# A change to a kernel

A Trainium2 kernel in raw Bass for eight cores. Each change is traced through the code before it is run; then its result is given, and at the end why.

## The inputs

From the reference program:

~~~python
D_MODEL = 1024
BATCH = 32
SEQ = 2048
DEPTH = 1
HEAD_DIM = 64
N_HEADS = D_MODEL // HEAD_DIM
N_HEADS_NA = N_HEADS // 2
N_HEADS_DIL = N_HEADS - N_HEADS_NA
GRID_W = 64
NA_ROWS_MAX = 8
NA_COLS = 16
DIL_PAIRS = ((128, 1), (512, 4), (2048, 16))
ROPE_THETA = 10000.0
N_GROUPS = 4
EXPERTS_PER_GROUP = 8
N_EXPERTS = N_GROUPS * EXPERTS_PER_GROUP
TOP_K_IN_GROUP = 2
D_EXPERT = 512
PLE_DIM = 256
EPS = 1e-6
NEG = -1e30
kernel_name = "hybrid_na_dilated_hiermoe_encoder"
def setup_inputs(seed: int = 0) -> dict:
    key = jax.random.key(seed)
    ks = jax.random.split(key, 23)
    f32 = jnp.float32
    D = D_MODEL
    na_w = N_HEADS_NA * HEAD_DIM
    dil_w = N_HEADS_DIL * HEAD_DIM
    def nrm(k, shape, sc):
        return sc * jax.random.normal(k, shape, f32)
    def gain(k, shape):
        return 1.0 + 0.05 * jax.random.normal(k, shape, f32)
    return {
        "x": nrm(ks[0], (BATCH, SEQ, D), 1.0),
        "p": nrm(ks[1], (DEPTH, BATCH, SEQ, PLE_DIM), 1.0),
        "g_attn": gain(ks[2], (DEPTH, D)),
        "w_qkv": nrm(ks[3], (DEPTH, D, 3 * D), D ** -0.5),
        "q_norm_na": gain(ks[4], (DEPTH, HEAD_DIM)),
        "k_norm_na": gain(ks[5], (DEPTH, HEAD_DIM)),
        "rpb_na": nrm(ks[6], (DEPTH, N_HEADS_NA, 2 * NA_ROWS_MAX - 1, 2 * NA_COLS - 1), 0.5),
        "q_norm_dil": gain(ks[7], (DEPTH, HEAD_DIM)),
        "k_norm_dil": gain(ks[8], (DEPTH, HEAD_DIM)),
        "g_out_na": gain(ks[9], (DEPTH, na_w)),
        "g_out_dil": gain(ks[10], (DEPTH, dil_w)),
        "w_o": nrm(ks[11], (DEPTH, D, D), D ** -0.5),
        "g_ffn": gain(ks[12], (DEPTH, D)),
        "w_router_group": nrm(ks[13], (DEPTH, D, N_GROUPS), D ** -0.5),
        "b_router_group": nrm(ks[14], (DEPTH, N_GROUPS), 0.01),
        "w_router_expert": nrm(ks[15], (DEPTH, N_GROUPS, D, EXPERTS_PER_GROUP), D ** -0.5),
        "b_router_expert": nrm(ks[16], (DEPTH, N_GROUPS, EXPERTS_PER_GROUP), 0.01),
        "w_exp_gate": nrm(ks[17], (DEPTH, N_EXPERTS, D, D_EXPERT), D ** -0.5),
        "w_exp_up": nrm(ks[18], (DEPTH, N_EXPERTS, D, D_EXPERT), D ** -0.5),
        "w_exp_down": nrm(ks[19], (DEPTH, N_EXPERTS, D_EXPERT, D), D_EXPERT ** -0.5),
        "g_ple": gain(ks[20], (DEPTH, D)),
        "w_ple_gate": nrm(ks[21], (DEPTH, D, D), D ** -0.5),
        "w_ple_proj": nrm(ks[22], (DEPTH, PLE_DIM, D), PLE_DIM ** -0.5),
    }
~~~

## The kernel

This version passes the check below. Parts that the changes do not touch are left out, as marked.

~~~python
import contextlib
import heapq
import numpy as np
import concourse.bass as bass
import concourse.mybir as mybir
from concourse.bass_utils import run_bass_kernel_spmd
F32 = mybir.dt.float32
BF16 = mybir.dt.bfloat16
U8 = mybir.dt.uint8
U32 = mybir.dt.uint32
ALU = mybir.AluOpType
AF = mybir.ActivationFunctionType
AX = mybir.AxisListType
S = 2048
D = 1024
NCORES = 8
EPS = 1e-6
NE = 32
# ... lines 19 to 38 left out
        self.alloc = alloc
# ... lines 40 to 58 left out
        self.count = 0
# ... lines 60 to 63 left out
        self.buf = Buf(name, excl=True)
        self.buf.tile = self
# ... lines 66 to 74 left out
        self.psall = psall
# ... lines 76 to 86 left out
class Op:
    __slots__ = ("alts", "deps", "is_dma", "dsem", "nbytes", "prio", "idx", "eng", "fns", "start", "fin", "need_inc",
                 "sem", "val", "succ", "nd", "ts", "te", "first_of", "last_of", "ready", "know", "grp")
# ... lines 90 to 106 left out
class Prog:
    ENGS = ("pe", "act", "dve", "pool", "sp")
    def __init__(self, nc):
        self.nc = nc
        self.E = {"pe": nc.tensor, "act": nc.scalar, "dve": nc.vector, "pool": nc.gpsimd, "sp": nc.sync}
# ... lines 112 to 195 left out
    def schedule(self, rate=285e3, lat=1.9):
# ... lines 197 to 219 left out
        left = len(ops)
# ... lines 221 to 233 left out
        while left:
# ... lines 235 to 274 left out
            for a in o.alts:
                ready[a[0]].remove(o)
                if a[0] == e:
                    al = a
# ... lines 279 to 305 left out
    def emit(self, stack, final):
# ... lines 307 to 329 left out
        for e in self.ENGS:
            for k in range(ep[e] + 1):
                handles[(e, k)] = stack.enter_context(nc.semaphore(f"s_{e}_{k}"))
        for s in self.dsems:
            if s.count:
                s.handle = stack.enter_context(nc.semaphore(f"d_{s.name}"))
# ... lines 336 to 368 left out
        for s in final:
            if s.count:
                self.E["sp"].wait_ge(s.handle, s.count)
        self.nwait = nwait
class Arena:
# ... lines 374 to 376 left out
        self.P = P
        self.top = 0
        self.peak = 0
    def alloc(self, shape, dtype, name="", bufs=1):
        isz = 2 if dtype == BF16 else 4
        n = int(np.prod(shape))
        size = (n * isz + 31) // 32 * 32
        off = self.top
        self.top += size
        self.peak = max(self.peak, self.top)
        assert self.top <= self.n, f"SBUF arena overflow at {name}: {self.top} > {self.n}"
        ap = self.t[:, off:off + n * isz].bitcast(dtype)
        if len(shape) == 2:
            ap = ap.rearrange("p (a b) -> p a b", a=shape[0])
        elif len(shape) == 3:
            ap = ap.rearrange("p (a b c) -> p a b c", a=shape[0], b=shape[1])
        al = self.P.alloc_reg(name, off, off + size)
        if bufs == 1:
            return ap, Buf(name, al)
        return ap, [Buf(f"{name}{i}", al) for i in range(bufs)]
# ... lines 397 to 430 left out
def _na_bias(rpb):
# ... lines 432 to 436 left out
    for R in range(4):
        kind = _na_kind(R)
        for blks, n, ms in _na_groups(R):
            vals = np.empty((8, 128, n), np.float32)
            for (I, J, r0, nr, c0, nc_, off) in blks:
# ... lines 442 to 446 left out
                ci = np.clip(kc - c + 15, 0, 30)
# ... lines 448 to 499 left out
def _rope_tables():
    half = 32
    inv = np.float32(10000.0) ** (-(np.arange(half, dtype=np.float32) / np.float32(half)))
    ang = np.arange(S, dtype=np.float32)[:, None] * inv[None, :].astype(np.float32)
# ... lines 504 to 507 left out
def _ck_layout():
    o = 0
    for n, w in (("ident", 128), ("wr", 288), ("brow", 36), ("gA", 8), ("gO", 8), ("gP", 8), ("gF", 8), ("m01", 1),
                 ("m2", 1), ("mneg", 1), ("pcol", 1), ("mhalf", 1), ("desc4", 4), ("desc32", 32), ("iota", NV), ("iotab", 128)):
# ... lines 512 to 515 left out
_CT = {"G4": (0, 512), "sel": (512, 64), "perm": (576, 128), "tri": (704, 128)}
_CT_N = 832
def _const_tables(inp):
# ... lines 519 to 525 left out
    wcat = np.concatenate([f("w_router_group")[0]] + [f("w_router_expert")[0][g] for g in range(4)], axis=1)
# ... lines 527 to 536 left out
    put("pcol", p[:, None])
    put("mhalf", -0.5)
    put("desc4", 4 - np.arange(4)[None, :])
    put("desc32", 32 - np.arange(32)[None, :])
    put("iota", np.arange(NV)[None, :])
    put("iotab", np.arange(128)[None, :])
    ct = np.zeros((128, _CT_N), np.float32)
    for gi, (qn, kn) in enumerate((("q_norm_na", "k_norm_na"), ("q_norm_dil", "k_norm_dil"))):
        for t, n in enumerate((qn, kn)):
            g = f(n).reshape(64)
            for h in range(2):
                for st in range(3):
                    rows = p[row == 4 * st + 2 * t + h]
                    c0 = (2 * gi + t) * 128 + 64 * h
                    ct[rows[:, None], c0 + np.arange(64)[None, :]] = g[None, :]
    for t in range(2):
        for h in range(2):
            for st in range(3):
                ct[64 * h:64 * h + 64, 512 + 32 * t + 4 * st + 2 * t + h] = 1.0
# ... lines 556 to 562 left out
def build_program(nseq=4, NT=7):
    nc = bass.Bass("TRN2", target_bir_lowering=False)
    def din(name, shape):
        return nc.dram_tensor(name, list(shape), F32, kind="ExternalInput").ap()
    def dscr(name, shape, dt):
        return nc.dram_tensor(name, list(shape), dt).ap()
    NCK = 16 * nseq
    NTOK = S * nseq
    x = din("x", [nseq, S, D])
    pin = din("p", [nseq, S, 256])
    w_qkv = din("w_qkv", [D, 3 * D])
    w_o = din("w_o", [D, D])
    w_eg = din("w_eg", [NE, D, 512])
    w_eu = din("w_eu", [NE, D, 512])
    w_ed = din("w_ed", [NE, 512, D])
    w_pg = din("w_pg", [D, D])
    w_pp = din("w_pp", [256, D])
    g_ffn = din("g_ffn", [1, D])
    c_keep = din("c_keep", [128, _CK_N])
    c_tmp = din("c_tmp", [128, _CT_N])
    c_bias = din("c_bias", [4, 128, _NA_TOT])
    c_mask = din("c_mask", [128, _MK_TOT])
    c_cos = din("c_cos", [128, S])
    c_sin = din("c_sin", [128, S])
    out = nc.dram_tensor("out", [nseq, S, D], F32, kind="ExternalOutput").ap()
    wqk_d = dscr("wqk_d", [8, 128, 2048], BF16)
    wv_d = dscr("wv_d", [128, 8, D], BF16)
    wo_d = dscr("wo_d", [128, 8, D], BF16)
    wpg_d = dscr("wpg_d", [128, 8, D], BF16)
    eb_d = dscr("eb_d", [4, 128, _NA_TOT], BF16)
    vna_d = [dscr(f"vna_d{i}", [S, 768], BF16) for i in range(2)]
    vdl_d = [dscr(f"vdl_d{i}", [4, S, 192], BF16) for i in range(2)]
    x1_d = dscr("x1_d", [NTOK, D], F32)
    h2_d = dscr("h2_d", [NTOK, D], BF16)
    NYR = NE * MR + NT * 128
    tab_d = dscr("tab_d", [128 * NV, 1], U32)
    y_d = dscr("y_d", [NYR, D], F32)
    wx_d = [dscr(f"wx_d{i}", [NE * 128, 4096], BF16) for i in range(3)]
    P = Prog(nc)
    P.tiles = []
    stack = contextlib.ExitStack()
# ... lines 604 to 609 stand in the diff
    def ptile(pool, name=""):
        t = pool.tile(name)
        P.tiles.append(t)
        return t
    DP = "dve"
    FS, FO = 70.0, 0.0
    def d_act(n, small=0.15):
        return small + 0.00084 * n
    def d_dve(n, slow=False):
        return 0.14 + (0.00107 if slow else 0.00055) * n
    def d_pool(n):
        return 0.12 + 0.0021 * n
    def pe(fns, dur, r, w, prio=None):
        return P.op([("pe", dur, fns)], r, w, prio=prio)
    def V(tile, lo=0, hi=None, pat=None, bf=False, rows=None, **kw):
        def f():
            a = tile.ap()
            if bf:
                a = a.bitcast(BF16)
            a = a[:, lo:hi] if rows is None else a[rows, lo:hi]
            return a.rearrange(pat, **kw) if pat else a
        return f
    def trs(t, src, n, idn, bf):
        def one(k):
            o = V(t, k * 128, (k + 1) * 128, bf=bf)
            return lambda e: e.transpose(o(), src(k), idn)
        return [one(k) for k in range(n)]
    def mm(o, l, rh, st, sp):
        return lambda e: e.matmul(o() if callable(o) else o, lhsT=l, rhs=rh, start=st, stop=sp, skip_group_check=True)
    def act(o, i, func, r, w, n, prio=None, **kw):
        return P.op([("act", d_act(n), [lambda e: e.activation(out=R_(o), in_=R_(i), func=func, **kw)])], r, w,
# ... lines 641 to 643 left out
    def tt(o, a, b, opx, r, w, n, slow=True, eng="dve", prio=None):
        f = [lambda e: e.tensor_tensor(out=R_(o), in0=R_(a), in1=R_(b), op=opx)]
        alts = []
        if "dve" in eng:
            alts.append(("dve", d_dve(n, slow), f))
        if "pool" in eng:
            alts.append(("pool", d_pool(n), f))
        return P.op(alts, r, w, prio=prio)
    def square(o, a, r, w, n):
        return P.op([("dve", d_dve(n), [lambda e: e.tensor_tensor(out=o, in0=a, in1=a, op=ALU.mult)]),
                     ("act", d_act(n), [lambda e: e.activation(out=o, in_=a, func=AF.Square)])], r, w)
    def ts(o, a, s1, s2, op0, op1, r, w, n, slow=True, eng="dve", prio=None):
        if s2 is None:
            f = [lambda e: e.tensor_scalar(out=R_(o), in0=R_(a), scalar1=s1, scalar2=None, op0=op0)]
        else:
            f = [lambda e: e.tensor_scalar(out=R_(o), in0=R_(a), scalar1=s1, scalar2=s2, op0=op0, op1=op1)]
        alts = []
        if "dve" in eng:
            alts.append(("dve", d_dve(n, slow), f))
        if "pool" in eng:
            alts.append(("pool", 0.12 + 0.001 * n, f))
        return P.op(alts, r, w, prio=prio)
    def stt(o, a, sc, b, op0, op1, r, w, n, prio=None):
        return P.op([("dve", 0.14 + 0.00118 * n, [lambda e: e.scalar_tensor_tensor(
            out=R_(o), in0=R_(a), scalar=sc, in1=R_(b), op0=op0, op1=op1)])], r, w, prio=prio)
    def cp(o, i, r, w, n, eng="act dve", slow=True, prio=None):
        alts = []
        if "dve" in eng:
            alts.append(("dve", d_dve(n, slow), [lambda e: e.tensor_copy(out=R_(o), in_=R_(i))]))
        if "act" in eng:
            alts.append(("act", d_act(n), [lambda e: e.copy(out=R_(o), in_=R_(i))]))
        if "pool" in eng:
            alts.append(("pool", 0.12 + 0.001 * n, [lambda e: e.tensor_copy(out=R_(o), in_=R_(i))]))
        return P.op(alts, r, w, prio=prio)
    def red(o, i, opx, r, w, n, prio=None):
        return P.op([("dve", d_dve(n, True), [lambda e: e.tensor_reduce(out=R_(o), in_=R_(i), axis=AX.X, op=opx)])],
                    r, w, prio=prio)
    def recip(o, i, r, w, n, prio=None):
        return P.op([("dve", 0.07 + 0.0066 * n, [lambda e: e.reciprocal(out=R_(o), in_=R_(i))])], r, w, prio=prio)
    def gsem(b):
        if b.gsem is None:
            b.gsem = P.sem("g_" + b.name)
        return b.gsem
    def load(o, i, r, w, nbytes, eng="sp", prio=None, after=(), pw=()):
        b = (list(w) + list(pw))[0]
        if eng == "pool":
            lsem = gsem(b)
        else:
            if b.lsem is None:
                b.lsem = P.sem("l_" + b.name)
            lsem = b.lsem
        return P.op([(eng, 0.07 if eng == "sp" else 0.95, [lambda e: e.dma_start(out=o, in_=i)])], r, w, pw,
                    dma=lsem, nbytes=nbytes, prio=prio, after=after)
    def store(o, i, src, pw, nbytes, eng="sp", prio=None):
        if src.ssem is None:
            src.ssem = P.sem("s_" + src.name)
        return P.op([(eng, 0.07, [lambda e: e.dma_start(out=o, in_=i)])], [src], [], pw, dma=src.ssem, nbytes=nbytes,
                    prio=prio)
    def gather(o, src, ix, r, w, nbytes, prio=None):
        return P.op([("pool", 1.25, [lambda e: e.indirect_dma_start(
            out=o, out_offset=None, in_=src, in_offset=bass.IndirectOffsetOnAxis(ap=ix, axis=0))])], r, w,
            dma=gsem(w[0]), nbytes=nbytes, prio=prio)
    ck, bCK = ar.alloc([_CK_N], F32, "ck")
    def C(n):
        o, w = _CK[n]
        return ck[:, o:o + w]
    ident_f = C("ident")
    Wr = C("wr").rearrange("p (k j) -> p k j", j=36)
    ident_b, bIb = ar.alloc([128], BF16, "identb")
    perm_b, bPerm = ar.alloc([128], BF16, "permb")
    tri_b, bTri = ar.alloc([128], BF16, "trib")
    ones_b, bOnes = ar.alloc([128], BF16, "onesb")
    sel_b, bSel = ar.alloc([64], BF16, "selb")
# ... lines 717 to 724 stand in the diff
    Tix, bTix = ar.alloc([NV], U32, "tix")
    Ttl, bTtl = ar.alloc([NT], U32, "ttl")
    Wia, bWia = ar.alloc([NT], U32, "wia")
    six = [ar.alloc([NCK], U32, f"six{k}") for k in range(2)]
    rs_t = [[ar.alloc([16], F32, f"rs{i}_{j}") for j in range(2)] for i in range(2)]
    sm, bSm = ar.alloc([64], F32, "sm", bufs=16)
    persist = ar.top
    dW = {n: Buf(n) for n in [f"wqk{i}" for i in range(8)] + ["wv", "wo", "wpg", "h2d", "yd", "tab"]}
    for i in range(3):
        dW[f"wx{i}"] = Buf(f"wx{i}")
    bEBd = [Buf(f"ebd{i}") for i in range(4)]
    bX1d = [Buf(f"x1d{i}") for i in range(NCK)]
    xT, bXT = ar.alloc([8, S], BF16, "xT", bufs=16)
    oT_lo = ar.top
    oT = ar.t[:, oT_lo:oT_lo + 8 * S * 2].bitcast(BF16).rearrange("p (a b) -> p a b", a=8)
    bOT = []
    for i in range(8):
        bOT += ar.alloc([S], BF16, f"oT{i}", bufs=4)[1]
    csT, bCS = ar.alloc([2, S], BF16, "cs", bufs=2)
    mk, bMk = ar.alloc([_MK_TOT], BF16, "mask")
    wo_lo = ar.top
    EBk = [ar.alloc([2, _NA_LEN[k]], BF16, f"eb{k}") for k in range(3)]
    abr = ar.ring(2, [2, 512], BF16, "ab")
    assert ar.top <= wo_lo + 16384
    ar.top = wo_lo
    Wo = ar.t[:, wo_lo:wo_lo + 16384].bitcast(BF16).rearrange("p (a b) -> p a b", a=8)
    bWo = [ar.alloc([4, D], BF16, f"Wo{i}")[1] for i in range(2)]
    base_T = ar.top
# ... lines 753 to 755 left out
    QK[2] = ar.alloc([2, S], BF16, "QK2", bufs=8)
    lnr = ar.ring(1, [512], F32, "lnr")
    hir = ar.ring(1, [512], BF16, "hi")
    in_hi = ar.top
    QK[0] = ar.alloc([2, S], BF16, "QK0", bufs=8)
    QK[1] = ar.alloc([2, S], BF16, "QK1", bufs=8)
# ... lines 762 to 767 left out
    def vslot(i):
        v_lo = ar.top
# ... lines 770 to 774 left out
        ar.top = v_lo
        v1 = ar.alloc([16, 192], BF16, f"v1_{i}")
        v2 = ar.alloc([16, 192], BF16, f"v2_{i}")
        v3 = ar.alloc([16, 192], BF16, f"v3_{i}")
        Vreg[i] = (vn, vm, v1, v2, v3)
# ... lines 780 to 783 left out
    sqo = [ar.alloc([S], BF16, "sqo", bufs=4)]
    T_hi = ar.top
    ar.top = base_T
    xs = ar.ring(3, [D], F32, "xs")
    xb = ar.ring(2, [D], BF16, "xb")
    Wvn, bWvn = ar.alloc([8, 512], BF16, "wvn")
    vst = ar.ring(2, [4, 192], BF16, "vsn")
    assert ar.top <= in_hi, (ar.top, in_hi)
    ar.top = vlo[1]
    xr = ar.ring(4, [D], F32, "xr")
    x1T = ar.ring(2, [8, 128], F32, "x1T")
    h2 = ar.ring(2, [D], BF16, "h2")
    CUT = 10
    Lg, bL = ar.alloc([16, 36], F32, "Lg", bufs=2)
    assert ar.top <= T_hi, (ar.top, T_hi)
    ar.top = oT_lo + 4 * 4096
    def route_set(n):
        return dict(rsm=ar.alloc([24, n], F32, "rsm", bufs=24), Mb=ar.alloc([32 * n], BF16, "Mb"),
                    rt=ar.ring(5, [n, 32], F32, "rt"), t4=ar.alloc([n, 4], F32, "t4"),
                    tku=ar.alloc([n], U32, "tku"), ixs=[ar.alloc([n], U32, f"ixs{k}_{n}") for k in range(2)])
    RS = [route_set(16)]
    Lr, bLr = ar.alloc([16, 36], F32, "Lr")
    assert ar.top <= oT_lo + 32768
    ar.top = base_T
    RS += [route_set(CUT), route_set(16 - CUT)]
    assert ar.top <= in_hi, (ar.top, in_hi)
    ar.peak = max(ar.peak, T_hi)
    build_program.mem = (persist, base_T, in_hi, T_hi, ar.n)
    assert T_hi <= ar.n, (T_hi, ar.n)
    load(ck, c_keep, [], [bCK], 128 * 4 * _CK_N)
    load(gfb, g_ffn[0:1, :].to_broadcast([128, D]), [], [bGf], 128 * 4096)
    ar.top = oT_lo
    ctmp, bCt = ar.alloc([_CT_N], F32, "ctmp")
    load(ctmp, c_tmp, [], [bCt], 128 * 4 * _CT_N)
    cp(ident_b, ident_f, [bCK], [bIb], 128, "dve")
    cp(perm_b, ctmp[:, 576:704], [bCt], [bPerm], 128, "dve")
    cp(tri_b, ctmp[:, 704:832], [bCt], [bTri], 128, "dve")
    cp(sel_b, ctmp[:, 512:576], [bCt], [bSel], 64, "dve")
    P.op([("pool", 0.2, [lambda e: e.memset(ones_b, 1.0)])], [], [bOnes])
# ... lines 823 to 825 left out
    ts(tokf, C("iota")[:, 0:16], 128.0, C("pcol"), ALU.mult, ALU.add, [bCK], [bTokf], 16)
    G4 = ctmp[:, 0:512].rearrange("p (g f) -> p g f", g=4)
    for g in (0, 2):
        ts(G4[:, g, :], G4[:, g, :], 0.125, None, ALU.mult, None, [bCt], [bCt], 128)
    ghi, bGhi = ar.alloc([4, 128], BF16, "ghi")
    glo, bGlo = ar.alloc([4, 128], F32, "glo")
    cp(ghi, G4, [bCt], [bGhi], 512, "dve")
    tt(glo, G4, ghi, ALU.subtract, [bCt, bGhi], [bGlo], 512)
    ts(glo, glo, C("m2"), None, ALU.mult, None, [bGlo, bCK], [bGlo], 512)
    stt(bcs_b, ghi, C("m01"), glo, ALU.mult, ALU.add, [bGhi, bGlo, bCK], [bBcs], 512)
    tt(Wr, Wr, C("gF").unsqueeze(2).to_broadcast([128, 8, 36]), ALU.mult, [bCK], [bCK], 288)
    assert ar.top <= oT_lo + 2 * 4096
    ar.top = oT_lo + 2 * 4096
# ... lines 839 to 841 left out
    ar.top = oT_lo + 6 * 4096
# ... lines 843 to 845 left out
    assert ar.top <= oT_lo + 32768
    npc = [0]
    def prep_piece(src, col, gain, dst, bd, after=(), only=None, into=None, eng="dve"):
        i = npc[0] % 2 if only is None else only
# ... lines 850 to 852 left out
        load(a, src.rearrange("(k p) n -> p k n", p=128)[:, :, col:col + 128], [], [ba], 1 << 19, after=after)
        tt(b, a, C(gain).unsqueeze(2).to_broadcast([128, 8, 128]), ALU.mult, [ba, bCK], [bb], 1024,
           eng=eng)
        store(dst, b, bb, [bd], 1 << 18)
    def prep_qk(i, **kw):
        return [(lambda t: lambda after=(): prep_piece(
            w_qkv, 1024 * t + 128 * i, "gA", wqk_d[i].rearrange("p (t k c) -> p t k c", t=2, k=8)[:, t],
            dW[f"wqk{i}"], after, **kw))(t) for t in range(2)]
    def prep_sq(src, c0, gain, dst, bd, **kw):
        return [(lambda j: lambda after=(): prep_piece(
            src, c0 + 128 * j, gain, dst[:, :, 128 * j:128 * j + 128], bd, after, **kw))(j) for j in range(8)]
    def prep_eb(pair):
        st = 988
        n = _NA_TOT // st
        def job(q):
            def f(after=()):
                for q_, first in ((q - 1, False), (q, True)):
                    if not 0 <= q_ < n:
                        continue
                    a, b = q_ * st, (q_ + 1) * st
                    f, bf = est_[q_ % 2]
                    g, bg = esb_[q_ % 2]
                    if first:
                        load(f, c_bias[pair][:, a:b], [], [bf], 512 * st, after=after)
                    else:
                        act(g, f, AF.Exp, [bf], [bg], st)
                        store(eb_d[pair][:, a:b], g, bg, [bEBd[pair]], 256 * st)
# ... lines 880 to 890 left out
    def precast(n, after):
        for _ in range(n):
            if not pcq:
                return
            wi, e, src, kk = pcq.pop(0)
# ... lines 896 to 926 left out
        P.prio = 1000 * s
# ... lines 928 to 954 left out
        def f():
            v, bv = vsd[c % 2]
            t = ptile(pM, "v")
            pe([mm(V(t), xT[:, k, c * 128:(c + 1) * 128], Wvd[k // 4][0][:, k % 4, :], k == 0, k == 7)
                for k in range(8)], 1.73, [bXT[c], Wvd[0][1], Wvd[1][1]], [t.buf])
            vw = v.rearrange("p g (t f) -> p g t f", t=3)[:, :, 0::2, :]
            cp(vw, V(t, pat="p (g t f) -> p g t f", g=4, t=2), [t.buf], [bv], 512)
            store(vdl_d[s % 2][:, c * 128:(c + 1) * 128, :].rearrange("g t f -> t g f"), v, bv, [bVD], 265000)
# ... lines 963 to 966 left out
    def proj_steps(s, i):
# ... lines 968 to 976 left out
        def project(t, nb):
            def f():
                pt = ptile(pM, "pj")
                pe([mm(V(pt), w[:, t, k, :], xT[:, k, nb * 512:(nb + 1) * 512], k == 0, k == 7) for k in range(8)],
                   1.73, [bw] + bXT[4 * nb:4 * nb + 4], [pt.buf])
                src = V(pt)
                if na and t == 1:
                    dst, bd = natk(nb), bK[nb]
                    src = V(pt, pat="p (i J j) -> p i J j", i=8, J=4)
                elif na:
                    dst, bd = QT[:, nb * 512:(nb + 1) * 512], bQ[nb]
                elif t == 1:
                    dst, bd = KT[:, nb * 512:(nb + 1) * 512], bK[nb]
                else:
                    dst, bd = rawq[nb]
                raws[(t, nb)] = (dst, bd)
                cp(dst, src, [pt.buf], [bd], 512)
                q, bq = sqr[4 * t + nb]
                if na and t == 1:
                    qv = q.rearrange("p (i J j) -> p i J j", i=8, J=4)
                else:
                    qv = q
                square(qv, dst, [bd], [bq], 512)
# ... lines 1000 to 1014 left out
        def normed(t, nb):
            def f():
                hl, bhl = hlr[i % 2]
                dst, bd = raws[(t, nb)]
                pt = ptile(pM, "bc")
                pe([mm(V(pt), bcs_b[32 * nb:32 * nb + 32, 2 * (0 if na else 1) + t, :], hl[32 * nb:32 * nb + 32, :],
                       True, True)], 0.217, [bhl, bBcs], [pt.buf])
                if na:
                    src = V(pt)
                    if t == 1:
                        src = V(pt, pat="p (i J j) -> p i J j", i=8, J=4)
                    tt(dst, dst, src, ALU.mult, [bd, pt.buf], [bd], 512)
                    return
                m = 4 * t + nb
                ab, bab = abr[m % 2]
                tt(dst, dst, V(pt), ALU.mult, [bd, pt.buf], [bd], 512)
                cs = slice(nb * 512, (nb + 1) * 512)
                tt(ab, dst.unsqueeze(1).to_broadcast([128, 2, 512]), csT[:, :, cs], ALU.mult, [bd] + bCS, [bab], 1024,
                   slow=False, eng=DP)
                rp = ptile(pM, "rp")
                pe([mm(V(rp), ident_b, ab[:, 0, :], True, False), mm(V(rp), perm_b, ab[:, 1, :], False, True)], 0.434,
                   [bab, bIb, bPerm], [rp.buf])
                if t == 1:
                    cp(KT[:, cs], V(rp), [rp.buf], [bK[nb]], 512)
                else:
                    dq = QT.rearrange("p (c r a) -> p c r a", c=4, r=4)[:, :, :, 32 * nb:32 * nb + 32]
                    cp(dq, V(rp, pat="p (a r c) -> p c r a", r=4, c=4), [rp.buf], bQ, 512)
# ... lines 1042 to 1044 left out
    def v_load(s, i, bVN, bVD):
        vn, vm, v1, v2, v3 = Vreg[(i // 2) % 2 if i < 4 else i % 2]
# ... lines 1047 to 1049 left out
        else:
            src = vdl_d[s % 2][i - 4]
# ... lines 1052 to 1056 left out
    def attention(s, i, steps, bVN, bVD, pc):
# ... lines 1058 to 1061 left out
        vn, vm, v1, v2, v3 = Vreg[(i // 2) % 2 if i < 4 else i % 2]
# ... lines 1063 to 1065 left out
        for u in range(4):
# ... lines 1067 to 1123 left out
            for g, (bl, n, mask, bm, bqk_, bvv) in enumerate(groups):
                P.prio = prio + 25.0 * g / ng
                st = ptile(pS, "S")
                fns = []
# ... lines 1128 to 1153 left out
                fns = []
# ... lines 1155 to 1183 left out
        P.prio = 1000 * s + 100 * (i + 1) + 101
        t = ptile(pM, "go")
        fns = []
# ... lines 1187 to 1203 left out
    def out_proj(s, c0, c1):
        (rsa, brsa), (rsb, brsb) = rs_t[s % 2]
        for r in range(c0, c1):
# ... lines 1207 to 1211 left out
            for k0, rs, brs in ((0, rsa, brsa), (4, rsb, brsb)):
                t = ptile(pS, "wo")
                fns = []
# ... lines 1215 to 1245 left out
        P.prio = 1000 * s + 939
        cp(Lr, Lg, bL, [bLr], 576, "dve", slow=False)
    def routing(s, c0, c1, R, Lr, bLr):
# ... lines 1249 to 1254 left out
        def s1(i):
# ... lines 1256 to 1287 left out
        w1, bw1 = RT["w1"]
        w2, bw2 = RT["w2"]
# ... lines 1290 to 1326 left out
    def scatter(r, R, after=()):
        tku, bTku = R["tku"]
        for k in range(2):
            ix, bix = R["ixs"][k]
            P.op([("pool", 1.25, [(lambda ix, r: lambda e: e.indirect_dma_start(
                out=tab_d, out_offset=bass.IndirectOffsetOnAxis(ap=ix[:, r:r + 1], axis=0), in_=tku[:, r:r + 1],
                in_offset=None, bounds_check=bnd, oob_is_err=False))(ix, r)])], [bix, bTku], [],
# ... lines 1334 to 1348 left out
    def eb_load(i):
        for k in range(3):
            e_, be = EBk[k]
            load(e_.rearrange("p h q -> p (h q)"), eb_d[i][:, _NA_OFF[k]:_NA_OFF[k] + 2 * _NA_LEN[k]], [bEBd[i]], [be],
                 512 * _NA_LEN[k])
    for s in range(nseq):
        bVN, bVD = vbufs[s]
        if s == 0:
# ... lines 1357 to 1379 left out
            kw = dict(only=1, eng="pool")
# ... lines 1381 to 1384 left out
        P.prio = 1000 * s + 10
# ... lines 1386 to 1399 left out
        P.prio = 1000 * s + 20
# ... lines 1401 to 1449 left out
    P.prio = 1000 * nseq
    ar.top = persist
# ... lines 1452 to 1468 left out
    ar.peak = max(ar.peak, ar.top)
# ... lines 1470 to 1490 left out
    def expert(W, bW, rows, nt, ntile, orows):
# ... lines 1492 to 1509 left out
        for f in range(4):
            for b in range(nb):
                cs = slice(b * bl, (b + 1) * bl)
                t = ptile(pS, "gu")
                fns = [mm(V(t, 0, bl), wg[:, k, f * 128:(f + 1) * 128], hT[:, k, cs], k == 0, k == 7) for k in range(8)]
                fns += [mm(V(t, 512, 512 + bl), wu[:, k, f * 128:(f + 1) * 128], hT[:, k, cs], k == 0, k == 7)
                        for k in range(8)]
                a0, a1 = b * bl // 128, ((b + 1) * bl + 127) // 128
                pe(fns, 16 * max(0.056, 0.00042 * bl), bhT[a0:a1] + [bW[0], bW[1]], [t.buf])
                sg, bs = sl[nsl[0] % 3]
                nsl[0] += 1
                act(sg[:, 0:bl], V(t, 0, bl), AF.Silu, [t.buf], [bs], bl)
                tt(aT[:, f, cs], V(t, 512, 512 + bl), sg[:, 0:bl], ALU.mult, [t.buf, bs], [baT], bl)
        for a in range(ntile):
# ... lines 1524 to 1526 left out
            if n == 128:
                for hb in range(2):
                    t = ptile(pV, "dn")
                    pe([mm(V(t), aT[:, f, a * 128:(a + 1) * 128], wd[:, f, 512 * hb:512 * hb + 512], f == 0,
                           f == 3) for f in range(4)], 0.87, [baT, bW[2]], [t.buf])
                    cp(y[:, 512 * hb:512 * hb + 512], V(t), [t.buf], [by], 512)
                orows(a, y, by)
            else:
                t = ptile(pV, "dn")
                pe([mm(V(t, rows=slice(64 * hb, 64 * hb + 64)), aT[:, f, a * 128:a * 128 + 64],
                       wd[:, f, 512 * hb:512 * hb + 512], f == 0, f == 3) for f in range(4) for hb in range(2)],
                   0.9, [baT, bW[2]], [t.buf])
                cp(y[:, 0:512], V(t), [t.buf], [by], 512)
                orows(a, y, by)
    def main_rows(e):
        def rows(a, dst, bd):
            n = min(128, MR - 128 * a)
            c = NA_ * e + a
            gather(dst[0:n], h2_d, Tix[0:n, c:c + 1], [bTix, dW["h2d"]], [bd], 2048 * n)
        return rows
    def part_store(o, i, src, nbytes, j):
        key = f"sp{j}"
        if not hasattr(src, key):
            setattr(src, key, P.sem(f"{src.name}_{key}"))
        P.op([("sp", 0.07, [lambda e: e.dma_start(out=o, in_=i)])], [src], [], [dW["yd"]], dma=getattr(src, key),
             nbytes=nbytes)
    def main_out(e):
        def f(a, y, by):
            o = e * MR + 128 * a
            if a < MT - 1:
                store(y_d[o:o + 128, :], y, by, [dW["yd"]], 1 << 19)
            else:
                for hb in range(2):
                    part_store(y_d[o:o + 64, 512 * hb:512 * hb + 512], y[64 * hb:64 * hb + 64, 0:512], by, 1 << 17, hb)
        return f
    def tail_out(g):
        def f(a, y, by):
            o = NE * MR + 128 * g
            part_store(y_d[o:o + 64, :], y[64:128, :], by, 1 << 18, 0)
            part_store(y_d[o + 64:o + 128, :], y[0:64, :], by, 1 << 18, 1)
        return f
    def tail_rows(g):
        def rows(a, dst, bd):
            gather(dst, h2_d, Ttl[:, g:g + 1], [bTtl, dW["h2d"]], [bd], 1 << 18)
        return rows
    for k in range(2):
        P.prio = 1000 * nseq - 1
        wload(k)
    for k, (e, g) in enumerate(order):
        P.prio = 1000 * nseq + 10 * k
# ... lines 1577 to 1580 left out
        if g is None:
# ... lines 1582 to 1584 left out
        if e == 0:
            P.prio = 1000 * nseq + 15
            f5c = lambda i, w=64: f5[:, i, 0:w]
            cnt2 = f5c(0).rearrange("p (e a) -> p e a", a=2)
            for a in range(2):
                ts(cnt2[:, :, a], base_t, MR + 128.0 * a, None, ALU.is_gt, None, [bBase], [bf5[0]], 32)
            src = 0
            sh = 1
            while sh < 64:
                d = 1 + (src == 1)
                cp(f5c(d)[:, 0:sh], f5c(src)[:, 0:sh], [bf5[src]], [bf5[d]], 32, "dve")
                tt(f5c(d)[:, sh:64], f5c(src)[:, sh:64], f5c(src)[:, 0:64 - sh], ALU.add, [bf5[src]], [bf5[d]], 64)
                src = d
                sh *= 2
            pos, bpos = f5c(3), bf5[3]
            tt(pos, f5c(src), f5c(0), ALU.subtract, [bf5[src], bf5[0]], [bpos], 64)
            ts(f5c(4), pos, float(NT), None, ALU.is_lt, None, [bpos], [bf5[4]], 64)
            tt(f5c(4), f5c(4), f5c(0), ALU.mult, [bf5[4], bf5[0]], [bf5[4]], 64)
            ts(f5c(5), f5c(4), -1000.0, 1000.0, ALU.mult, ALU.add, [bf5[4]], [bf5[5]], 64)
            tt(pos, pos, f5c(4), ALU.mult, [bpos, bf5[4]], [bpos], 64)
            tt(pos, pos, f5c(5), ALU.add, [bpos, bf5[5]], [bpos], 64)
            tt(f3, C("iota")[:, 0:NT].unsqueeze(2).to_broadcast([128, NT, 64]),
               pos.unsqueeze(1).to_broadcast([128, NT, 64]), ALU.is_equal, [bCK, bpos], [bf3], 64 * NT)
            ev = f5c(6).rearrange("p (e a) -> p e a", a=2)
            cp(ev, C("iota")[:, 0:32].unsqueeze(2).to_broadcast([128, 32, 2]), [bCK], [bf5[6]], 64, "dve")
            tt(f4, f3, f5c(6).unsqueeze(1).to_broadcast([128, NT, 64]), ALU.mult, [bf3, bf5[6]], [bf4], 64 * NT)
            red(f5c(7, NT), f4, ALU.add, [bf4], [bf5[7]], 64 * NT)
            ts(f5c(20, NT), f5c(7, NT), 128.0, C("pcol"), ALU.mult, ALU.add, [bf5[7], bCK], [bf5[20]], NT)
            cp(Wia, f5c(20, NT), [bf5[20]], [bWia], NT, "dve")
            for hb in range(2):
                h = slice(64 * hb, 64 * hb + 64)
                cp(f5[h, 8, 0:64].rearrange("p (e a) -> p e a", a=2),
                   Tlo[h].rearrange("p (e a) -> p e a", a=NA_)[:, :, MT - hb:MT - hb + 2], [bTlo], [bf5[8]], 64, "dve")
            tt(f4, f3, f5c(8).unsqueeze(1).to_broadcast([128, NT, 64]), ALU.mult, [bf3, bf5[8]], [bf4], 64 * NT)
            red(f5c(9, NT), f4, ALU.add, [bf4], [bf5[9]], 64 * NT)
            cp(Ttl, f5c(9, NT), [bf5[9]], [bTtl], NT, "dve")
            posv = pos.rearrange("p (e a) -> p e a", a=2)
            M0, M1 = float(MR), MR + 128.0
            for k in range(2):
                rk, brk = RT[f"rk{k + 1}"]
                ee, bee = RT[f"e{k + 1}"]
                ww, bww = RT[f"w{k + 1}"]
                c_ = lambda i: f5[:, 10 + i, 0:NCK]
                bc_ = lambda i: bf5[10 + i]
                tt(f1, C("iota")[:, 0:32].unsqueeze(1).to_broadcast([128, NCK, 32]),
                   ee.unsqueeze(2).to_broadcast([128, NCK, 32]), ALU.is_equal, [bCK, bee], [bf1], 32 * NCK)
                for a in range(2):
                    tt(f2, f1, posv[:, :, a].unsqueeze(1).to_broadcast([128, NCK, 32]), ALU.mult, [bf1, bpos], [bf2],
                       32 * NCK)
                    red(c_(a), f2, ALU.add, [bf2], [bc_(a)], 32 * NCK)
                ts(c_(2), rk, M0, None, ALU.is_ge, None, [brk], [bc_(2)], NCK)
                ts(c_(3), rk, M1, None, ALU.is_ge, None, [brk], [bc_(3)], NCK)
                tt(c_(1), c_(1), c_(0), ALU.subtract, [bc_(1), bc_(0)], [bc_(1)], NCK)
                tt(c_(1), c_(1), c_(3), ALU.mult, [bc_(1), bc_(3)], [bc_(1)], NCK)
                tt(c_(0), c_(0), c_(1), ALU.add, [bc_(0), bc_(1)], [bc_(0)], NCK)
                ts(c_(4), c_(0), float(NT), None, ALU.is_lt, None, [bc_(0)], [bc_(4)], NCK)
                ts(c_(5), rk, M1 + 128.0, None, ALU.is_lt, None, [brk], [bc_(5)], NCK)
                tt(c_(4), c_(4), c_(5), ALU.mult, [bc_(4), bc_(5)], [bc_(4)], NCK)
                ts(c_(5), c_(4), -1.0, 1.0, ALU.mult, ALU.add, [bc_(4)], [bc_(5)], NCK)
                tt(c_(5), c_(5), c_(2), ALU.mult, [bc_(5), bc_(2)], [bc_(5)], NCK)
                ts(c_(5), c_(5), -1.0, 1.0, ALU.mult, ALU.add, [bc_(5)], [bc_(5)], NCK)
                stt(c_(6), ee, M0, rk, ALU.mult, ALU.add, [bee, brk], [bc_(6)], NCK)
                stt(c_(7), c_(0), 128.0, rk, ALU.mult, ALU.add, [bc_(0), brk], [bc_(7)], NCK)
                stt(c_(7), c_(3), -128.0, c_(7), ALU.mult, ALU.add, [bc_(3), bc_(7)], [bc_(7)], NCK)
                ts(c_(7), c_(7), NE * M0 - M0, None, ALU.add, None, [bc_(7)], [bc_(7)], NCK)
                tt(c_(7), c_(7), c_(6), ALU.subtract, [bc_(7), bc_(6)], [bc_(7)], NCK)
                tt(c_(7), c_(7), c_(2), ALU.mult, [bc_(7), bc_(2)], [bc_(7)], NCK)
# ... lines 1652 to 1658 stand in the diff
    ar.top = max(ar.top, B_hi)
    Wpg, bWpg = ar.alloc([8, D], BF16, "wpg")
    ar.top = persist
    y1r = ar.ring(4, [D], F32, "y1")
    y2r = ar.ring(4, [D], F32, "y2")
    plr = ar.ring(3, [256], BF16, "pl")
    pTr = ar.ring(3, [2, 128], BF16, "pT")
    xbr = ar.ring(2, [D], BF16, "xb2")
    xTr = ar.ring(2, [8, 128], BF16, "x2T")
    sgr = ar.ring(2, [D], F32, "sg")
    outr = ar.ring(3, [D], F32, "ot")
    assert ar.top <= F_lo
    ar.peak = max(ar.peak, ar.top)
    P.prio = 1000 * nseq + 500
    load(Wpg, wpg_d, [dW["wpg"]], [bWpg], 2 << 20)
    load(Wpp, w_pp.rearrange("(k p) n -> p k n", p=128), [], [bWpp], 1 << 20, eng="pool")
    for m in range(NCK):
        P.prio = 1000 * nseq + 510 + m
        s, r = m // 16, m % 16
        x2, bx2 = x2r[m % 4]
        y1, by1 = y1r[m % 4]
        y2, by2 = y2r[m % 4]
        pl, bpl = plr[m % 3]
# ... lines 1682 to 1686 left out
        load(x2, x1_d[m * 128:(m + 1) * 128, :], [bX1d[m]], [bx2], 1 << 19)
        load(pl, pin[s].rearrange("(a r) j -> r a j", r=16)[r], [], [bpl], 1 << 17, eng="pool")
        gather(y1, y_d, six[0][0][:, m:m + 1], [six[0][1], dW["yd"]], [by1], 1 << 19)
        gather(y2, y_d, six[1][0][:, m:m + 1], [six[1][1], dW["yd"]], [by2], 1 << 19)
        stt(x2, y1, RT["w1"][0][:, m:m + 1], x2, ALU.mult, ALU.add, [by1, bx2, RT["w1"][1]], [bx2], 1024)
        stt(x2, y2, RT["w2"][0][:, m:m + 1], x2, ALU.mult, ALU.add, [by2, bx2, RT["w2"][1]], [bx2], 1024)
        q = 8 + m % 4
        sv = sm[:, 4 * q:4 * q + 1]
        act(sg, x2, AF.Square, [bx2], [bsg, bSm[q]], 1300, accum_out=sv)
        rv = sm[:, 4 * q + 2:4 * q + 3]
        rstd(q)
        cp(xb2, x2, [bx2], [bxb2], 1024, "pool act")
        t = ptile(pM, "ct")
        pe(trs(t, (lambda b_: lambda k: b_[:, k * 128:(k + 1) * 128])(xb2), 8, ident_b, True), 0.45, [bxb2, bIb],
           [t.buf])
        cp(xT2, V(t, pat="p (k q) -> p k q", bf=True, k=8), [t.buf], [bxT2], 1024)
        t = ptile(pM, "cp")
        pe(trs(t, (lambda b_: lambda k: b_[:, k * 128:(k + 1) * 128])(pl), 2, ident_b, True), 0.12, [bpl, bIb],
           [t.buf])
        cp(pT, V(t, 0, 256, "p (k q) -> p k q", bf=True, k=2), [t.buf], [bpT], 256)
        t = ptile(pS, "cg")
        pe([mm(V(t, 512 * hb, 512 * hb + 512), xT2[:, k, :],
               Wpg[:, k, 512 * hb:512 * hb + 512], k == 0, k == 7) for hb in range(2) for k in range(8)], 3.46,
           [bxT2, bWpg], [t.buf])
        act(sg, V(t), AF.Sigmoid, [t.buf, bSm[q]], [bsg], 1100, scale=rv)
        for hb in range(2):
            hs = slice(512 * hb, 512 * hb + 512)
            t = ptile(pV, "cq")
            pe([mm(V(t), pT[:, k, :], Wpp[:, k, hs], k == 0, k == 1) for k in range(2)], 0.44,
               [bpT, bWpp], [t.buf])
            tt(ot[:, hs], V(t), sg[:, hs], ALU.mult, [t.buf, bsg], [bot], 512)
        tt(ot, ot, x2, ALU.add, [bot, bx2], [bot], 1024, eng=DP)
# ... lines 1719 to 1724 stand in the diff
def _host_inputs(inp, nseq, ncores):
    f32 = lambda a: np.ascontiguousarray(np.asarray(a, dtype=np.float32))
    ck, ct = _const_tables(inp)
    cos, sin = _rope_tables()
    shared = {
        "w_qkv": f32(inp["w_qkv"][0]),
        "w_o": f32(inp["w_o"][0]),
        "w_eg": f32(inp["w_exp_gate"][0]),
        "w_eu": f32(inp["w_exp_up"][0]),
        "w_ed": f32(inp["w_exp_down"][0]),
        "w_pg": f32(inp["w_ple_gate"][0]),
        "w_pp": f32(inp["w_ple_proj"][0]),
        "g_ffn": f32(inp["g_ffn"]).reshape(1, D),
        "c_keep": ck,
        "c_tmp": ct,
        "c_bias": _na_bias(f32(inp["rpb_na"])[0]),
        "c_mask": _dil_masks(),
        "c_cos": cos,
        "c_sin": sin,
    }
    xs = f32(inp["x"])
    ps_ = f32(inp["p"][0])
    maps = []
    for i in range(ncores):
        m = dict(shared)
        m["x"] = xs[i * nseq:(i + 1) * nseq]
        m["p"] = ps_[i * nseq:(i + 1) * nseq]
        maps.append(m)
    return maps
def kernel(**inputs):
    B = np.asarray(inputs["x"]).shape[0]
    nseq = B // NCORES
    nc = build_program(nseq=nseq)
    maps = _host_inputs(inputs, nseq, NCORES)
    res = run_bass_kernel_spmd(nc, maps, core_ids=list(range(NCORES)))
    outs = [np.asarray(r["out"], dtype=np.float32) for r in res.results]
    return np.concatenate(outs, axis=0)
~~~

## The check

Each version is built for the chip and then run in the instruction-level simulator with its race detector on. The run must end, and the outputs must be finite and agree with the reference within bounds. A version can fail by a data race, a semaphore race, a deadlock, NaN or inf, wrong values, a read of memory that it has not written, or a refusal by the build. The simulator fills memory that was never written with NaN and refuses most reads of bytes that still belong to an earlier tile.

## Change 1, to the kernel above

~~~diff
--- before.py
+++ after.py
@@ -604,6 +604,7 @@
     ar = Arena(nc, P, stack, 207 * 1024)
     bnd = stack.enter_context(nc.gpsimd.register("bnd"))
     nc.gpsimd.reg_mov(bnd, 128 * NV - 1)
+    left = {e: stack.enter_context(P.E[e].register(f"left_{e}")) for e in P.ENGS}
     psall = stack.enter_context(nc.psum_tensor("psall", [128, 4096], F32))[:, :]
     pS = Pool(psall, [0, 2], 2)
     pM = pV = Pool(psall, [4, 5, 6, 7], 1)
@@ -717,8 +718,10 @@
     bcs_b, bBcs = ar.alloc([4, 128], BF16, "bcsb")
     gfb, bGf = ar.alloc([D], F32, "gfb")
     RT = {}
-    for n in ("rk1", "rk2", "e1", "e2", "w1", "w2"):
+    for n in ("rk1", "rk2", "e1", "e2", "w1", "w2", "v1", "v2"):
         RT[n] = ar.alloc([NCK], F32, n)
+    left_t, bLeft = ar.alloc([4], F32, "left")
+    flag, bFlag = ar.alloc([1], U32, "flag")
     base_t, bBase = ar.alloc([32], F32, "base")
     Tlo, bTlo = ar.alloc([NV], F32, "tlo")
     tokf, bTokf = ar.alloc([16], F32, "tokf")
@@ -1652,7 +1655,19 @@
                 tt(c_(7), c_(7), c_(6), ALU.add, [bc_(7), bc_(6)], [bc_(7)], NCK)
                 tt(c_(7), c_(7), c_(5), ALU.mult, [bc_(7), bc_(5)], [bc_(7)], NCK)
                 cp(six[k][0], c_(7), [bc_(7)], [six[k][1]], NCK, "dve")
+                vv, bvv = RT[f"v{k + 1}"]
+                ts(c_(8), c_(5), -1.0, 1.0, ALU.mult, ALU.add, [bc_(5)], [bc_(8)], NCK)
+                tt(vv, ww, c_(8), ALU.mult, [bww, bc_(8)], [bvv], NCK)
+                red(left_t[:, k:k + 1], c_(8), ALU.add, [bc_(8)], [bLeft], NCK)
                 tt(ww, ww, c_(5), ALU.mult, [bww, bc_(5)], [bww], NCK)
+            tt(left_t[:, 2:3], left_t[:, 0:1], left_t[:, 1:2], ALU.add, [bLeft], [bLeft], 1)
+            left_b, bLb = left_t[:, 3:4].bitcast(BF16)[:, 0:1], bLeft
+            cp(left_b, left_t[:, 2:3], [bLeft], [bLb], 1, "dve")
+            t = ptile(pM, "left")
+            pe([mm(V(t, 0, 1), ones_b, left_b, True, True)], 0.1, [bOnes, bLb], [t.buf])
+            cp(flag, V(t, 0, 1), [t.buf], [bFlag], 1, "dve")
+            for e_ in P.ENGS:
+                P.op([(e_, 0.2, [(lambda r: lambda e: e.reg_load(r, flag[0:1, 0:1]))(left[e_])])], [bFlag], [])
     ar.top = F_lo
     x2r = ar.ring(4, [D], F32, "x2")
     Wpp, bWpp = ar.alloc([2, D], BF16, "wpp")
@@ -1719,6 +1734,127 @@
         store(out[s].rearrange("(a r) d -> r a d", r=16)[r], ot, bot, [], 1 << 19)
     P.schedule()
     P.emit(stack, [outr[i][1].ssem for i in range(3)])
+    ar.top = persist
+    al = lambda shape, dt, n: ar.alloc(shape, dt, n)[0]
+    cf = al([8], F32, "o_cf")
+    ci = al([8], U32, "o_ci")
+    oh = al([NCK], F32, "o_oh")
+    ot_ = al([NCK], F32, "o_ot")
+    s6 = [al([NCK], F32, f"o_s{k}") for k in range(2)]
+    sel = al([8], F32, "o_sel")
+    h2c = al([D], BF16, "o_h2")
+    hTc = al([8, 128], BF16, "o_hT")
+    x2c = al([D], F32, "o_x2")
+    yc = [al([D], F32, f"o_y{k}") for k in range(2)]
+    plf = al([256], F32, "o_plf")
+    plb = al([256], BF16, "o_plb")
+    pTc = al([2, 128], BF16, "o_pT")
+    wc = [al([4096], BF16, f"o_w{k}") for k in range(3)]
+    slc = al([128], BF16, "o_sl")
+    aTc = al([4, 128], BF16, "o_aT")
+    xbc = al([D], BF16, "o_xb")
+    sgc = al([D], F32, "o_sg")
+    Wpg2 = al([8, D], BF16, "o_wpg")
+    Wpp2 = al([2, D], BF16, "o_wpp")
+    osem = nc.alloc_semaphore("osem")
+    V_, G_, A_, T_ = nc.vector, nc.gpsimd, nc.scalar, nc.tensor
+    def step(e, *fns):
+        for i, f in enumerate(fns):
+            if i and e is not T_:
+                e.drain()
+            f()
+        nc.all_engine_barrier()
+    def moves(e, *fns):
+        for f in fns:
+            f().then_inc(osem, 16)
+        e.wait_ge(osem, 16 * len(fns))
+        e.sem_clear(osem)
+        nc.all_engine_barrier()
+    def fetch(o, src, ix):
+        return lambda: G_.indirect_dma_start(out=o, out_offset=None, in_=src,
+                                             in_offset=bass.IndirectOffsetOnAxis(ap=ix, axis=0))
+    def vts(o, i, s1, s2, op0, op1):
+        kw = {} if op1 is None else dict(op1=op1)
+        return lambda: V_.tensor_scalar(out=o, in0=i, scalar1=s1, scalar2=s2, op0=op0, **kw)
+    def vtt(o, a, b, op):
+        return lambda: V_.tensor_tensor(out=o, in0=a, in1=b, op=op)
+    def vcp(o, i):
+        return lambda: V_.tensor_copy(out=o, in_=i)
+    def vstt(o, a, sc, b, op0, op1):
+        return lambda: V_.scalar_tensor_tensor(out=o, in0=a, scalar=sc, in1=b, op0=op0, op1=op1)
+    def tmm(o, l, r, st, sp):
+        return lambda: T_.matmul(o, lhsT=l, rhs=r, start=st, stop=sp, skip_group_check=True)
+    def ttr(o, i):
+        return lambda: T_.transpose(o, i, ident_b)
+    ps = lambda b, n=512: psall[:, 512 * b:512 * b + n]
+    psb = lambda b: psall[:, 512 * b:512 * b + 512].bitcast(BF16)
+    pcol = C("pcol")
+    flat = lambda a: a.rearrange("s t j -> (s t) j")
+    regs = bass.RegisterHandles([left[e] for e in P.ENGS])
+    with nc.If(nc.snap(regs, min_val=0, max_val=4 * S * 2) > 0):
+        nc.all_engine_barrier()
+        moves(nc.sync, lambda: nc.sync.dma_start(out=Wpg2, in_=wpg_d))
+        moves(G_, lambda: G_.dma_start(out=Wpp2, in_=w_pp.rearrange("(k p) n -> p k n", p=128)))
+        step(V_, vcp(s6[0], six[0][0]), vcp(s6[1], six[1][0]), lambda: V_.memset(cf[:, 0:1], 0.0))
+        with nc.Fori(0, NCK):
+            nc.all_engine_barrier()
+            fns = [vts(cf[:, 1:2], cf[:, 0:1], 128.0, pcol, ALU.mult, ALU.add),
+                   vcp(ci[:, 0:1], cf[:, 1:2]),
+                   vts(cf[:, 2:3], pcol, 16.0, cf[:, 0:1], ALU.mult, ALU.add)]
+            for j in range(1, nseq):
+                fns += [vts(cf[:, 3:4], cf[:, 0:1], 16.0 * j, 2032.0, ALU.is_ge, ALU.mult),
+                        vtt(cf[:, 2:3], cf[:, 2:3], cf[:, 3:4], ALU.add)]
+            fns += [vcp(ci[:, 1:2], cf[:, 2:3]),
+                    vts(oh, C("iota")[:, 0:NCK], cf[:, 0:1], None, ALU.is_equal, None)]
+            for j, a in enumerate([RT[n][0] for n in ("w1", "w2", "v1", "v2", "e1", "e2")] + s6):
+                fns += [vtt(ot_, oh, a, ALU.mult),
+                        (lambda j: lambda: V_.tensor_reduce(out=sel[:, j:j + 1], in_=ot_, axis=AX.X, op=ALU.add))(j)]
+            fns += [vcp(ci[:, 2:4], sel[:, 6:8]), lambda: V_.memset(cf[:, 4:5], 0.0)]
+            step(V_, *fns)
+            moves(G_, fetch(h2c, h2_d, ci[:, 0:1]), fetch(x2c, x1_d, ci[:, 0:1]), fetch(yc[0], y_d, ci[:, 2:3]),
+                  fetch(yc[1], y_d, ci[:, 3:4]), fetch(plf, flat(pin), ci[:, 1:2]))
+            step(V_, vcp(plb, plf), *[vstt(x2c, yc[k], sel[:, k:k + 1], x2c, ALU.mult, ALU.add) for k in range(2)])
+            step(T_, *[ttr(psb(0)[:, 128 * k:128 * k + 128], h2c[:, 128 * k:128 * k + 128]) for k in range(8)],
+                 *[ttr(psb(1)[:, 128 * k:128 * k + 128], plb[:, 128 * k:128 * k + 128]) for k in range(2)])
+            step(V_, vcp(hTc, psb(0).rearrange("p (k q) -> p k q", k=8)),
+                 vcp(pTc, psb(1)[:, 0:256].rearrange("p (k q) -> p k q", k=2)))
+            with nc.Fori(0, NE):
+                nc.all_engine_barrier()
+                step(V_, vts(cf[:, 5:6], cf[:, 4:5], 128.0, pcol, ALU.mult, ALU.add), vcp(ci[:, 4:5], cf[:, 5:6]),
+                     vts(cf[:, 6:7], sel[:, 4:5], cf[:, 4:5], sel[:, 2:3], ALU.is_equal, ALU.mult),
+                     vts(cf[:, 7:8], sel[:, 5:6], cf[:, 4:5], sel[:, 3:4], ALU.is_equal, ALU.mult),
+                     vtt(cf[:, 6:7], cf[:, 6:7], cf[:, 7:8], ALU.add),
+                     vts(cf[:, 4:5], cf[:, 4:5], 1.0, None, ALU.add, None))
+                moves(G_, *[fetch(wc[k], wx_d[k], ci[:, 4:5]) for k in range(3)])
+                wgc = [wc[k].rearrange("p (k f) -> p k f", k=8) for k in range(2)]
+                wdc = wc[2].rearrange("p (f d) -> p f d", f=4)
+                for f in range(4):
+                    step(T_, *[tmm(ps(2 + m, 128), wgc[m][:, k, 128 * f:128 * f + 128], hTc[:, k, :], k == 0, k == 7)
+                               for m in range(2) for k in range(8)])
+                    step(A_, lambda: A_.activation(out=slc, in_=ps(2, 128), func=AF.Silu))
+                    step(V_, vtt(aTc[:, f, :], ps(3, 128), slc, ALU.mult))
+                step(T_, *[tmm(ps(4 + hb), aTc[:, f, :], wdc[:, f, 512 * hb:512 * hb + 512], f == 0, f == 3)
+                           for hb in range(2) for f in range(4)])
+                step(V_, *[vstt(x2c[:, 512 * hb:512 * hb + 512], ps(4 + hb), cf[:, 6:7],
+                                x2c[:, 512 * hb:512 * hb + 512], ALU.mult, ALU.add) for hb in range(2)])
+            nc.all_engine_barrier()
+            step(A_, lambda: A_.activation(out=sgc, in_=x2c, func=AF.Square, accum_out=sm[:, 0:1]))
+            step(G_, lambda: G_.tensor_scalar(out=sm[:, 2:3], in0=sm[:, 0:1], scalar1=1.0 / D, scalar2=EPS,
+                                              op0=ALU.mult, op1=ALU.add),
+                 lambda: G_.tensor_tensor(out=sm[:, 2:3], in0=sm[:, 2:3], in1=C("mhalf"), op=ALU.pow))
+            step(V_, vcp(xbc, x2c))
+            step(T_, *[ttr(psb(0)[:, 128 * k:128 * k + 128], xbc[:, 128 * k:128 * k + 128]) for k in range(8)])
+            step(V_, vcp(hTc, psb(0).rearrange("p (k q) -> p k q", k=8)))
+            step(T_, *[tmm(ps(2 + hb), hTc[:, k, :], Wpg2[:, k, 512 * hb:512 * hb + 512], k == 0, k == 7)
+                       for hb in range(2) for k in range(8)],
+                 *[tmm(ps(4 + hb), pTc[:, k, :], Wpp2[:, k, 512 * hb:512 * hb + 512], k == 0, k == 1)
+                   for hb in range(2) for k in range(2)])
+            step(A_, lambda: A_.activation(out=sgc, in_=psall[:, 1024:2048], func=AF.Sigmoid, scale=sm[:, 2:3]))
+            step(V_, vtt(sgc, psall[:, 2048:3072], sgc, ALU.mult), vtt(x2c, x2c, sgc, ALU.add),
+                 vts(cf[:, 0:1], cf[:, 0:1], 1.0, None, ALU.add, None))
+            moves(G_, lambda: G_.indirect_dma_start(
+                out=flat(out), out_offset=bass.IndirectOffsetOnAxis(ap=ci[:, 1:2], axis=0), in_=x2c, in_offset=None))
+        nc.all_engine_barrier()
     build_program.info = dict(nops=len(P.ops), nwait=P.nwait, nsem=P.nsem, peak=ar.peak, makespan=P.makespan)
     build_program.prog = P
     return nc
~~~

### Trace

1. Hunks in order.
- Hunk 1: one register `left_{e}` on each of pe, act, dve, pool, sp.
- Hunk 2: persistent SBUF grows by `v1`, `v2` ([64] fp32, 256 B each), `left_t` and `flag` (32 B each), 576 B in all.
- Hunk 3: at `e == 0`, writes `c_(8)` = `f5[:, 18, 0:64]`, `v1`, `v2`, `left_t`, a `pM` tile, `flag`, then one `reg_load` per engine.
- Hunk 4: after `P.emit`, new buffers from `persist`, semaphore `osem`, and an `nc.If` block with `Fori(0, 64)` around `Fori(0, 32)`, using PSUM banks 0 to 5.

2. Space. The arena is 207 × 1024 = 211968 B, and `persist`, `base_T` and `T_hi` all move up by 576 B against `assert T_hi <= ar.n`. The sizes that form `T_hi` are left out, so that total cannot be formed. The fallback buffers per partition: `h2c` 2048, `hTc` 2048, `x2c` 4096, `yc` 8192, `plf` 1024, `plb` 512, `pTc` 512, `wc` 24576, `slc` 256, `aTc` 1024, `xbc` 2048, `sgc` 4096, `Wpg2` 16384, `Wpp2` 4096, small ones about 1100. That is about 72 KB above `persist`, far inside the arena.

3. Hunk 3 scratch. Is `f5[:, 18]` in range and free? The passing code writes `f5c(20, NT)`, so index 18 exists. The printed uses are 0 to 9, 10 to 17 and 20, so 18 is unused there. `c_(5)` is 1 for a served token and 0 for a dropped one; `c_(8) = 1 - c_(5)`. `vv = ww * c_(8)` stands before `tt(ww, ww, c_(5), ...)`, and declares `bww` as a read, so it takes the unmasked weight. `v1` is fully written at k = 0 and `v2` at k = 1.

4. `left_t`. Column 0 is written at k = 0, column 1 at k = 1, column 2 by the add, and bytes 12 to 13 by the bf16 copy. The start is 4-byte aligned. The matmul reads only those 2 bytes. Every op names `bLeft`. The per-partition sum is at most 128, exact in bf16.

5. The count matmul. `ones_b` [128,128] bf16 against `left_b` [128,1] bf16 gives [128,1] fp32 with `start=True`, in a one-bank `pM` tile guarded by `t.buf`. `cp(flag, V(t, 0, 1), ..., "dve")` has one PSUM input and an SBUF output, converting fp32 to uint32 as `cp(Wia, ...)` does. The total is at most 16384 = `4 * S * 2`, which matches `max_val`.

6. The `reg_load` ops read `flag[0:1, 0:1]` and declare `[bFlag]` as a read, so each is ordered behind the VectorE copy. `flag` is written once, so no later op depends on them and no increment is asked of them by the printed lines. How `P.op` and `emit` treat an op with an empty write list on pe or sp is left out. Each load precedes the `nc.If` in its engine's program. The Trainium skill does not say more about register loads.

7. Is the branch taken? `MR` is left out, but `M1 = MR + 128`, the 64-row last tile and `NT=7` tail tiles show the capacity. Each core routes 8192 × 2 = 16384 assignments over 32 experts, a mean of 512. The passing version zeroes `ww` for every dropped assignment and still agrees with the reference, which points to a count of 0 on these inputs. With 0 on all five registers the block is skipped, and the outputs are those of the passing code. A few drops within tolerance cannot be excluded, so the block is traced too.

8. Entry to the block. The new buffers alias `y1r`, `y2r` and the other rings from `persist`. Are earlier DMAs on those bytes complete? `emit` ends with `self.E["sp"].wait_ge(s.handle, s.count)` on the three `outr` store semaphores. Each store follows the ops that consumed the gathers and loads of its chunk, so those had completed. `nc.all_engine_barrier()` is the first line of the block and carries this to the other engines.

9. `osem`. First use: one SP DMA, 0 to 16, wait 16, clear, barrier. In the chunk loop: five fetches, wait 80; three weight fetches, wait 48; one scatter, wait 16. The Trainium skill, DMA: Bandwidth & Descriptors, warns that a partial count on a shared semaphore proves nothing about one DMA. Here the wait is always for the full sum, 16 × `len(fns)`. The clear is on the waiting engine after the wait, and the barrier precedes the next increment. The skill asks that a DMA semaphore be 0 at first use, which the clear restores. The semaphore serves both the SP and Pool queues, whereas the passing code keeps `gsem` apart from `lsem`; the Trainium skill does not say that this is refused, and it stays an open risk.

10. Indices. Chunk m, partition p: `ci[:,0] = 128m + p`, the row of `x1_d` as in `x1_d[m * 128:(m + 1) * 128]`. The output row should be 2048s + 16p + r. m = 0: 16p. m = 16: 16p + 16 + 2032 = 2048 + 16p. m = 63: 16p + 63 + 3 × 2032 = 6144 + 15 + 16p, top row 8191 of 8192. The rows are unique within the scatter. `ci[:,4] = 128e + p` tops at 4095 of `NE * 128` rows. A dropped token has `six` = 0, a valid row with weight 0.

11. Same-engine order. The Trainium skill, VectorE: DVE Perf Modes, states that consecutive VectorE ops are not safe for read-after-write without a wait. `step` puts `e.drain()` between all non-PE instructions and a barrier after the last. `cf[:,0]` is set by the memset before the loop, `cf[:,4]` before the inner loop, `cf[:,3]` before its add, and all 8 columns of `sel` before `ci[:,2:4]`.

12. PSUM. Transposes write bf16 into banks 0 and 1, unit step and even runs. Gate and up use banks 2 and 3, each its own group with `k == 0` as start; down uses banks 4 and 5. The final gate uses banks 2 and 3, columns 1024:2048, and the projection banks 4 and 5, columns 2048:3072, matching both reads. Each VectorE op has one PSUM input, GpSimd touches none, and barriers keep engines off a shared bank. The casting loads are on Pool: `Wpp2` casts there, `plf` is fp32 to fp32, `Wpg2` is bf16 to bf16 on SP.

13. Weighing. No printed line shows a certain fault. The open risks are all at build or entry: the 576 B growth against `T_hi`, the control-flow and register calls, and the shared `osem`. The riskiest new access that always runs is the five `reg_load` reads of `flag[0:1, 0:1]`, closed by the declared read `[bFlag]` behind `cp(flag, V(t, 0, 1), [t.buf], [bFlag], 1, "dve")`. The forecast is that the count is 0, the block is skipped and the version passes.

Verdict before the run: it passes the check (chance of passing: 60 in 100).

### Result

The version failed with a semaphore race.

~~~text
SemaphoreRace: Pool (I-35628) drains, which waits for semaphore $239  to reach 16, the software DGE's count for the DMAs it queued on it, but the semaphore is at 0 after being decremented or cleared by Pool (I-35619) without a dma_reset: on hardware Pool is still waiting (dma_reset the semaphore before clearing it).
~~~

## Why change 1 failed

Another version passed the same check. Against the failing version (the hunks that bear on the fault; 3 others are left out):

~~~diff
--- before.py
+++ after.py
@@ -1756,7 +1756,9 @@
     sgc = al([D], F32, "o_sg")
     Wpg2 = al([8, D], BF16, "o_wpg")
     Wpp2 = al([2, D], BF16, "o_wpp")
-    osem = nc.alloc_semaphore("osem")
+    osem = [nc.alloc_semaphore(f"osem{i}") for i in range(6)]
+    o0 = osem[1].num
+    assert [h.num for h in osem[1:]] == list(range(o0, o0 + 5))
     V_, G_, A_, T_ = nc.vector, nc.gpsimd, nc.scalar, nc.tensor
     def step(e, *fns):
         for i, f in enumerate(fns):
@@ -1764,11 +1766,13 @@
                 e.drain()
             f()
         nc.all_engine_barrier()
-    def moves(e, *fns):
-        for f in fns:
-            f().then_inc(osem, 16)
-        e.wait_ge(osem, 16 * len(fns))
-        e.sem_clear(osem)
+    def moves(*fns):
+        for h, f in zip(osem[1:], fns):
+            f().then_inc(h, 16)
+        for h, f in zip(osem[1:], fns):
+            G_.wait_ge(h, 16)
+        G_.dma_reset(range(o0, o0 + 5))
+        G_.sem_clear(range(o0, o0 + 5))
         nc.all_engine_barrier()
     def fetch(o, src, ix):
         return lambda: G_.indirect_dma_start(out=o, out_offset=None, in_=src,
@@ -1793,8 +1797,9 @@
     regs = bass.RegisterHandles([left[e] for e in P.ENGS])
     with nc.If(nc.snap(regs, min_val=0, max_val=4 * S * 2) > 0):
         nc.all_engine_barrier()
-        moves(nc.sync, lambda: nc.sync.dma_start(out=Wpg2, in_=wpg_d))
-        moves(G_, lambda: G_.dma_start(out=Wpp2, in_=w_pp.rearrange("(k p) n -> p k n", p=128)))
+        nc.sync.dma_start(out=Wpg2, in_=wpg_d).then_inc(osem[0], 16)
+        nc.sync.wait_ge(osem[0], 16)
+        moves(lambda: G_.dma_start(out=Wpp2, in_=w_pp.rearrange("(k p) n -> p k n", p=128)))
         step(V_, vcp(s6[0], six[0][0]), vcp(s6[1], six[1][0]), lambda: V_.memset(cf[:, 0:1], 0.0))
         with nc.Fori(0, NCK):
             nc.all_engine_barrier()
~~~

The rule comes from the message: a Pool drain waits until a semaphore reaches the software DGE's count of the DMAs queued on it, so `dma_reset` must precede a clear.

The only printed clear is `e.sem_clear(osem)` in `moves`, inside the `nc.If`, so the block ran and $239 is likely `osem`. The count of 16 means one Pool DMA, which fits the first Pool use, `G_.dma_start(out=Wpp2, ...)`:
- The DMA raises `osem` from 0 to 16, and the DGE counts 16.
- `e.wait_ge(osem, 16 * len(fns))` passes.
- The clear (I-35619) sets the semaphore to 0 while the DGE count stays 16.
- The next Pool drain (I-35628), likely inside `nc.all_engine_barrier()`, waits for 16 and finds 0.

The original kernel's printed Pool loads and gathers use `gsem` semaphores, which no printed line clears; the semaphore of its scatter is left out.

The repair puts `G_.dma_reset(range(o0, o0 + 5))` after the waits and before `G_.sem_clear(range(o0, o0 + 5))`. By the message's rule this is a cure, not a silencing. It also gives each Pool DMA of one `moves` call its own semaphore and moves the SP load to `osem[0]`, which is never cleared; either edit alone is not run.

The message states that Pool would still be waiting on hardware, which is a hang; a chip run is not run.

The trace in hindsight. Step 9 went wrong. It accepted "The clear is on the waiting engine after the wait, and the barrier precedes the next increment", and treated the clear as a full return to 0. It assumed that the explicit `wait_ge` was the only wait on `osem`, and never asked what the barrier or `e.drain()` on Pool waits for. The printed code showed the novelty: `e.sem_clear(osem)` runs with `e` = `G_` directly after software-DGE DMAs, with no `dma_reset`, while no printed line of the original kernel clears a `gsem` semaphore.

Step 7's "points to a count of 0" was inferred from a pass within tolerance; the message shows the block executing. Step 13's "open risks are all at build or entry" and "the block is skipped" are therefore false. Its "No printed line shows a certain fault" is false too, since `e.sem_clear(osem)` on Pool without a `dma_reset` is printed.

Of the other risks named, sharing `osem` between SP and Pool is not what the message reports, and the passing version drops it. The 576 B growth and the register loads remain there. The space and index counts recount correctly.

To carry over. When raw Bass code clears a semaphore that GpSimd-issued DMAs have incremented, check that `dma_reset` on it stands between the wait and `sem_clear`, since the next Pool drain still waits for the software DGE's count. Weigh a block under `nc.If` as executed unless printed lines prove the condition false.
